# A change to a kernel

A Trainium2 kernel in raw Bass. Each change is traced through the code before it is run; then its result is given, and at the end why.

## The inputs

From the reference program:

~~~python
D_MODEL = 1024
BATCH = 1
SEQ = 1024
DEPTH = 1
N_MIXERS = 2
N_A_LAYERS = (DEPTH + N_MIXERS - 1) // N_MIXERS
N_B_LAYERS = DEPTH // N_MIXERS
A_HEADS = D_MODEL // 128
A_HEAD_DIM = 128
A_V_DIM = 128
Q_RANK = 256
KV_RANK = 256
IDX_HEADS = 8
IDX_DIM = 64
TOPK_MAX = 256
Q_BLOCK = 128
A_IN = Q_RANK + KV_RANK + IDX_DIM + IDX_HEADS
NUM_BUCKETS = 32
MAX_DISTANCE = 128
G_HEADS = 4
G_KD = D_MODEL // 2
G_VD = D_MODEL
G_DK = G_KD // G_HEADS
G_DV = G_VD // G_HEADS
G_RANK = 16
GATE_TAU = 16.0
CHUNK = 64
B_IN = 2 * G_KD + 2 * G_VD + G_RANK
D_FF = 2816
CONV_WIDTH = 3
EPS = 1e-6
N_META = 16
HEAD_DIM = 64
ATTN_HEADS = (D_MODEL // 2) // HEAD_DIM
KV_HEADS = 2
GQA_GROUP = ATTN_HEADS // KV_HEADS
ATTN_WIDTH = ATTN_HEADS * HEAD_DIM
KV_WIDTH = KV_HEADS * HEAD_DIM
LRU_WIDTH = D_MODEL // 2
LRU_BLOCKS = 8
LRU_BLOCK = LRU_WIDTH // LRU_BLOCKS
LRU_C = 8.0
CONV_WIDTH_2 = 4
WINDOW = 128
BLOCK = 128
PAD = BLOCK - N_META
MIX_WIDTH = ATTN_WIDTH + LRU_WIDTH
NEG = -1e30
def setup_inputs(seed=0):
    out = dict(first_inputs(seed))
    for name, value in second_inputs(seed + 1).items():
        if name != "x":
            out[name + "_2"] = value
    return out
def setup_inputs(seed=0):
    import zlib
    import numpy as np
    out = dict(_drawn_inputs(seed))
    spreads = {}
    factors = {'rel_bias': 3.861,
     'a_g_cq': 3.954,
     'g_mix': 2.908,
     'f_conv_b': 4.479,
     'b_a_2': 45.091,
     'b_x_2': 22.216,
     'attn_sinks_2': 8.0}
    for name, (base, spread) in spreads.items():
        noise = np.random.default_rng([zlib.crc32(name.encode()), seed]).standard_normal(out[name].shape)
        drawn = base * np.exp(spread * noise) if base else spread * noise
        out[name] = __import__('jax').numpy.asarray(drawn.astype(out[name].dtype))
    for name, factor in factors.items():
        out[name] = (out[name] * factor).astype(out[name].dtype)
    return out
~~~

## The kernel

This version passes the check below. Parts that the changes do not touch are left out, as marked.

~~~python
from contextlib import ExitStack
from math import ceil, log
import numpy as np
import concourse.bass as bass
from concourse import mybir
P = 128
F32 = mybir.dt.float32
F32R = mybir.dt.float32r
I32 = mybir.dt.int32
ALU = mybir.AluOpType
ACT = mybir.ActivationFunctionType
AX = mybir.AxisListType
# ... lines 13 to 41 left out
    def sb(self, stack, name, shape, dt=F32):
        self.n += 1
        return stack.enter_context(self.nc.sbuf_tensor(f"{name}_{self.n}", shape, dt))
    def sb_right(self, stack, name, shape, dt=F32):
# ... lines 46 to 115 left out
def select_keys(c, d, score, mask):
# ... lines 117 to 130 left out
    with ExitStack() as st:
# ... lines 132 to 134 left out
        names = ("count", "goal", "took", "step", "step_up", "pos", "neg", "sgn", "up", "down", "final", "above", "keep",
# ... lines 136 to 146 left out
        with nc.Block() as block:
# ... lines 148 to 154 left out
            def _(act):
                def count(i):
                    act.wait_ge(cand_s, i + 1)
                    for qt in ON_ACT:
                        nc.scalar.activation(at(junk, qt), at(score, qt), ACT.Sign, bias=one(cand[i % 2], qt),
                                             scale=1.0, accum_out=one(s["count"], qt)).then_inc(act_count, 1)
# ... lines 161 to 172 left out
                for i in range(LAST):
                    count(i)
# ... lines 175 to 183 left out
            def _(dve):
                def count(i):
                    dve.wait_ge(cand_s, i + 1)
                    for qt in on_dve:
                        nc.vector.tensor_scalar(at(junk, qt), at(score, qt), one(cand[i % 2], qt), None, ALU.is_ge,
                                                ALU.add, accum_out=one(s["count"], qt)).then_inc(dve_count, 1)
                def choose(i):
                    dve.wait_ge(dve_count, n_dve * (i + 1))
                    dve.wait_ge(act_count, n_act * (i + 1))
                    nc.vector.tensor_tensor(s["took"][:, :], s["count"][:, :], s["goal"][:, :], ALU.is_ge)\
# ... lines 194 to 223 left out
                dve.sem_inc(cand_s, 1)
                for i in range(LAST):
                    count(i)
# ... lines 227 to 240 left out
                for qt in ON_ACT:
                    op = nc.vector.tensor_scalar(at(junk, qt), at(score, qt), one(s["above"], qt), None, ALU.is_ge,
                                                 ALU.add, accum_out=one(s["count"], qt))
                op.then_inc(above_s, 1)
                dve.wait_ge(above_s, 1)
                nc.vector.tensor_scalar(s["took"][:, negated], s["count"][:, negated], float(TOPK), None, ALU.is_ge)\
# ... lines 247 to 263 left out
            def _(pool):
# ... lines 265 to 271 left out
                def next_pair(i):
                    then(nc.gpsimd.tensor_tensor(raised[i % 2][:, :], cand[i % 2][:, :], s["up"][:, :], ALU.mult))
                    then(nc.gpsimd.tensor_tensor(cand[(i + 1) % 2][:, :], cand[i % 2][:, :], s["down"][:, :], ALU.mult))
                    pool.sem_inc(next_s, 1)
# ... lines 276 to 281 left out
                pool.sem_inc(next_s, 1)
# ... lines 283 to 305 left out
                for i in range(FIRST_BIT, LAST):
# ... lines 307 to 316 left out
                    pool.sem_inc(next_s, 1)
# ... lines 318 to 346 left out
def front(c, d, work, first, idx):
# ... lines 348 to 392 left out
    A, B, C, S = pair
# ... lines 394 to 423 left out
    with st, nc.Block() as block:
# ... lines 425 to 490 left out
        def _(pe):
            def total(of, src, to, need, count):
                pe.wait_ge(need, count)
# ... lines 494 to 699 left out
        def _(dve):
# ... lines 701 to 718 left out
            def shift_kv_weights():
# ... lines 720 to 729 left out
                dve.sem_inc(shifted_s, 1)
# ... lines 731 to 832 left out
                        query(h + 1)
                        if h == 0:
                            dve.wait_ge(spread_s, 3)
                            dve.wait_ge(tkv_s, 2)
                            norm(tkv[0], 0, 3, A, ckv_n)
                            norm(tkv[1], 1, 4, A, ckv_n)
                    if h == 0 and 3 <= i < 5:
                        dve.wait_ge(ckv_hi_s, i - 2)
                        dve.wait_ge(ckv_n, i - 2)
                        low(tkv[i - 3], i - 3, "g_ckv", ckv_hi, ckv_lo, ckv_lo_s)
            dve.wait_ge(ckv_lo_s, 2)
    return cq_hi, cq_lo, ckv_hi, ckv_lo, mask, window, score
def attention(c, d, cq_hi, cq_lo, ckv_hi, ckv_lo, mask, window, o, wo_raw):
    nc = c.nc
    SCALE = HD ** -0.5
    EARLY = 6
    ROUNDS, TILES, AHEAD = HEADS // 2, 2 * QT, 2
    NEAR, PROBS, PT, HALVES = 4, 4, 2, 2
    with ExitStack() as st:
        raw = c.sb(st, "wh_raw", [P, 6 * P])
        w_hi = c.sb(st, "wh_hi", [P, 4 * P], F32R)
        w_lo = c.sb(st, "wh_lo", [P, 4 * P], F32R)
        w_v = c.sb(st, "wh_v", [P, 2 * P])
        ckv = c.sb(st, "ckv", [P, 2, T])
        proj_hi = [c.sb(st, f"proj_hi{b}", [P, 2, T], F32R) for b in range(2)]
        proj_lo = [c.sb(st, f"proj_lo{b}", [P, 2, T], F32R) for b in range(2)]
        proj_v = [c.sb(st, f"proj_v{b}", [P, T]) for b in range(2)]
        near = [c.sb(st, f"near{i}", [P, 2 * P]) for i in range(NEAR)]
        prob = [c.sb(st, f"prob{i}", [P, T]) for i in range(PROBS)]
        pt = [c.sb(st, f"pt{i}", [P, T]) for i in range(PT)]
        top_far, top, neg_top, total, inv = (c.sb(st, n, [P, QT]) for n in ("top_far", "top", "neg_top", "total", "inv"))
        ring = [c.ps(st, f"ring{i}", [P, 2, 512]) for i in range(2)]
        turned = c.ps(st, "turned", [P, T])
        out = [c.ps(st, f"head_out{i}", [P, 512]) for i in range(HALVES)]
        wo_loaded, w_loaded, w_hi_s, w_lo_s, full, free, proj_hi_s = (c.sem(n) for n in (
            "wo_first_loaded", "wh_loaded", "wh_hi", "wh_lo", "ring_full", "ring_free", "proj_hi_done"))
        near_s, far_top_s, neg_s, exp_s, inv_s, prob_s, turned_s, pt_s, pv_s, out_s, ckv_s = (
            c.sem(n) for n in ("near_done", "far_top_done", "neg_top_done", "exp_done", "inv_done",
                               "prob_done", "turned_done", "pt_done", "pv_done", "out_copied", "ckv_summed"))
        order = [(0, "proj", n) for n in range(3)]
        for hh in range(2):
            for qt in range(QT):
                if hh == 0 and qt == EARLY:
                    order += [(1, "proj", n) for n in range(3)]
                order.append((hh, "logits", qt))
        place = {use: u for u, use in enumerate(order)}
        PER = len(order)
        def tile(i, hh, qt):
            return i * (2 * QT) + (QT * hh + qt)
        def parts(qt):
            return max(0, (qt - 1) * P), (P if qt == 0 else 0)
        def rounds(eng, body):
            with eng.Fori(0, ROUNDS - 1) as i:
                body(i, False)
            body(ROUNDS - 1, True)
        def ahead(i, m, last, project, logits):
            if m >= TILES:
                if last:
                    return
                i, m = i + 1, m - TILES
            if m in (0, EARLY):
                project(i, int(m == EARLY))
            logits(i, m // QT, m % QT)
        with nc.Block() as block:
            @block.sync
            def _(sp):
                sp.dma_start(raw[:, :], d["w_heads"][0]).then_inc(w_loaded, 16)
                with sp.Fori(1, HEADS) as h:
                    sp.wait_ge(w_lo_s, h)
                    sp.dma_start(raw[:, :], d["w_heads"][h]).then_inc(w_loaded, 16)
                for n in range(2):
                    sp.dma_start(wo_raw[n][:, :], d["a_w_o"][n]).then_inc(wo_loaded, 16)
                sp.wait_ge(wo_loaded, 32)
            @block.gpsimd
            def _(pool):
                def weights(i, hh):
                    pool.wait_ge(w_hi_s, i * 2 + (hh + 1))
                    nc.gpsimd.tensor_tensor(w_lo[:, :], raw[:, 0:4 * P], f32(w_hi[:, :]), ALU.subtract)\
                        .then_inc(w_lo_s, 1)
                count = pool.alloc_register("near_count")
# ... lines 913 to 920 stand in the diff
                                            mask[:, mask_at(qt) + before:mask_at(qt + 1)], ALU.subtract)\
                        .then_inc(near_s, 1)
                def body(i, last):
                    for m in range(TILES):
                        if m == 2:
                            weights(i, 1)
                        if m == 10 and not last:
                            weights(i + 1, 0)
                        near_part(i, m // QT, m % QT)
                for k in range(2):
                    nc.gpsimd.tensor_tensor(ckv[:, k, :], f32(ckv_hi[:, k, :]), f32(ckv_lo[:, k, :]), ALU.add)\
                        .then_inc(ckv_s, 1)
                weights(0, 0)
                rounds(pool, body)
            @block.tensor
            def _(pe):
                def project(i, hh):
                    for n in range(3):
                        project_one(i, hh, n)
                def project_one(i, hh, n):
                    u = place[hh, "proj", n]
                    if n == 0:
                        pe.wait_ge(w_lo_s, i * 2 + (hh + 1))
                    pe.wait_ge(free, i * PER + (u + 1))
                    if n == 2:
                        for j in range(QT):
                            for k in range(2):
                                mm = nc.tensor.matmul(ring[u % 2][:, j // 4, (j % 4) * P:(j % 4 + 1) * P],
                                                      ckv[:, k, j * P:(j + 1) * P], w_v[:, k * P:(k + 1) * P],
                                                      start=(k == 0), stop=(k == 1))
                        mm.then_inc(full, 1)
                        return
                    x_hi, x_lo = (cq_hi, cq_lo) if n == 0 else (ckv_hi, ckv_lo)
                    for j in range(2):
                        for k in range(2):
                            ks = slice((2 * n + k) * P, (2 * n + k + 1) * P)
                            s = slice(j * 512, (j + 1) * 512)
                            mm = three_products(nc, ring[u % 2][:, j, :], w_hi[:, ks], w_lo[:, ks],
                                                x_hi[:, k, s], x_lo[:, k, s], k == 0, k == 1)
                    mm.then_inc(full, 1)
                def logits(i, hh, qt):
                    u = place[hh, "logits", qt]
                    pe.wait_ge(free, i * PER + (u + 1))
                    q = slice(qt * P, (qt + 1) * P)
                    for s0 in range(0, (qt + 1) * P, 512):
                        s = slice(s0, min(s0 + 512, (qt + 1) * P))
                        mm = three_products(nc, ring[u % 2][:, s0 // 512, 0:s.stop - s0], proj_hi[hh][:, 0, q],
                                            proj_lo[hh][:, 0, q], proj_hi[hh][:, 1, s], proj_lo[hh][:, 1, s],
# ... lines 969 to 975 stand in the diff
                                                 c.ident[:, :])
                    mm.then_inc(turned_s, 1)
                def times_v(i, hh, qt):
                    pe.wait_ge(pt_s, tile(i, hh, qt) + 2)
                    if qt % 4 == 0:
                        pe.wait_ge(out_s, i * 4 + (2 * hh + qt // 4 + 1))
                    for j in range(qt + 1):
                        s = slice(j * P, (j + 1) * P)
                        mm = nc.tensor.matmul(out[qt // 4][:, (qt % 4) * P:(qt % 4 + 1) * P], proj_v[hh][:, s],
                                              pt[qt % PT][:, s], start=(j == 0), stop=(j == qt))
                    mm.then_inc(pv_s, 1)
                def body(i, last):
                    for m in range(TILES):
                        ahead(i, m + AHEAD, last, project, logits)
                        turn(i, m // QT, m % QT)
                        if m:
                            times_v(i, (m - 1) // QT, (m - 1) % QT)
                    times_v(i, 1, QT - 1)
                pe.wait_ge(ckv_s, 2)
                for m in range(AHEAD):
                    ahead(0, m, False, project, logits)
                rounds(pe, body)
            @block.scalar
            def _(act):
                def weights(i, hh):
                    act.wait_ge(w_loaded, i * 32 + 16 * (hh + 1))
                    nc.scalar.copy(w_v[:, :], raw[:, 4 * P:6 * P])
                    nc.scalar.copy(w_hi[:, :], raw[:, 0:4 * P]).then_inc(w_hi_s, 1)
                def project(i, hh):
                    for n in range(2):
                        u = place[hh, "proj", n]
                        act.wait_ge(full, i * PER + (u + 1))
                        nc.scalar.activation(proj_hi[hh][:, n, :].rearrange("p (a b) -> p a b", a=2),
                                             ring[u % 2][:, :, :], ACT.Copy, scale=SCALE if n == 0 else 1.0)\
                            .then_inc(proj_hi_s, 1)
                    act.wait_ge(full, i * PER + (place[hh, "proj", 2] + 1))
                    if hh == 0:
                        weights(i, 1)
# ... lines 1014 to 1020 stand in the diff
                                         accum_out=total[:, qt:qt + 1]).then_inc(exp_s, 1)
                def copy_turned(i, hh, qt):
                    act.wait_ge(turned_s, tile(i, hh, qt) + (1 + PROBS))
                    act.wait_ge(pv_s, tile(i, hh, qt) + 1)
                    w = (qt + 1) * P
                    nc.scalar.copy(pt[qt % PT][:, 0:w], turned[:, 0:w]).then_inc(pt_s, 1)
                def output(i, hh, half):
                    act.wait_ge(pv_s, tile(i, hh, 4 * half + 4) + PT)
                    nc.scalar.copy(o[:, bass.ds(i * 2 + hh, 1), half * 512:(half + 1) * 512]
                                   .rearrange("p a n -> p (a n)"), out[half][:, :]).then_inc(out_s, 1)
                def body(i, last):
                    for m in range(TILES):
                        if (m + AHEAD) % TILES in (0, EARLY) and not (last and m + AHEAD == TILES):
                            if m + AHEAD < TILES:
                                project(i, 1)
                            else:
                                project(i + 1, 0)
                        copy_turned(i, m // QT, m % QT)
                        ahead(i, m + AHEAD, last, lambda i, hh: None, exp)
                        if m in (5, 9, 13):
                            output(i, (m - 2) // QT, (m - 2) % QT // 4)
                    output(i, 1, 1)
                act.sem_inc(out_s, HALVES)
                weights(0, 0)
                for m in range(AHEAD):
                    ahead(0, m, False, project, exp)
                rounds(act, body)
                act.wait_ge(out_s, HALVES * (HEADS + 1))
            @block.vector
            def _(dve):
                def project(i, hh):
                    for n in range(2):
                        u = place[hh, "proj", n]
                        dve.wait_ge(proj_hi_s, i * 4 + (2 * hh + n + 1))
                        to = proj_lo[hh][:, n, :].rearrange("p (a b) -> p a b", a=2)
                        top_part = f32(proj_hi[hh][:, n, :]).rearrange("p (a b) -> p a b", a=2)
                        nc.vector.scalar_tensor_tensor(to, ring[u % 2][:, :, :], SCALE if n == 0 else 1.0, top_part,
                                                       ALU.mult, ALU.subtract).then_inc(free, 1)
                    u = place[hh, "proj", 2]
                    dve.wait_ge(full, i * PER + (u + 1))
                    nc.vector.tensor_copy(proj_v[hh][:, :].rearrange("p (a b) -> p a b", a=2), ring[u % 2][:, :, :])\
                        .then_inc(free, 1)
                def logits(i, hh, qt):
                    u = place[hh, "logits", qt]
                    before, j0 = parts(qt)
                    w = (qt + 1) * P
                    src = ring[u % 2][:, :, :].rearrange("p a b -> p (a b)")
                    dve.wait_ge(full, i * PER + (u + 1))
                    first = -BIG
                    dve.reg_mov(count, tile(i, hh, qt) + 1)
                    dve.wait_ge(free, 2)
                    dve.wait_ge(near_s, count)
                    dve.wait_ge(turned_s, count)
                    if before:
                        nc.vector.tensor_tensor_reduce(prob[qt % PROBS][:, 0:before], src[:, 0:before],
                                                       mask[:, mask_at(qt):mask_at(qt) + before], 1.0, -BIG,
                                                       ALU.subtract, ALU.max, top_far[:, qt:qt + 1])\
                            .then_inc(far_top_s, 1)
                        first = top_far[:, qt:qt + 1]
                        dve.reg_mov(count, i * (2 * (QT - 2)) + ((QT - 2) * hh + qt - 1))
                        dve.wait_ge(free, 2)
                        dve.wait_ge(far_top_s, count)
                    nc.vector.tensor_tensor_reduce(prob[qt % PROBS][:, before:w], src[:, before:w],
                                                   near[qt % NEAR][:, j0:2 * P], 1.0, first,
                                                   ALU.add, ALU.max, top[:, qt:qt + 1]).then_inc(free, 1)
                    dve.wait_ge(free, i * PER + (u + 1 + 2))
                    nc.vector.tensor_scalar(neg_top[:, qt:qt + 1], top[:, qt:qt + 1], -1.0, None, ALU.mult)\
                        .then_inc(neg_s, 1)
                def normalize(i, hh, qt):
                    w = (qt + 1) * P
                    dve.wait_ge(exp_s, tile(i, hh, qt) + 1)
                    nc.vector.reciprocal(inv[:, qt:qt + 1], total[:, qt:qt + 1]).then_inc(inv_s, 1)
                    dve.wait_ge(inv_s, tile(i, hh, qt) + 1)
                    nc.vector.tensor_scalar(prob[qt % PROBS][:, 0:w], prob[qt % PROBS][:, 0:w], inv[:, qt:qt + 1], None,
# ... lines 1095 to 1101 stand in the diff
                def body(i, last):
                    for m in range(TILES):
                        ahead(i, m + AHEAD, last, project, logits)
                        if m + 1 < TILES:
                            normalize(i, (m + 1) // QT, (m + 1) % QT)
                        elif not last:
                            normalize(i + 1, 0, 0)
                for m in range(AHEAD):
                    ahead(0, m, False, project, logits)
                normalize(0, 0, 0)
                rounds(dve, body)
class OutWeights:
    def __init__(self, c, st, d):
        self.c, self.d = c, d
        self.raw = [c.sb(st, f"o_raw{h}", [P, KT * P]) for h in range(2)]
        self.hi = [c.sb(st, f"o_hi{h}", [P, KT * P], F32R) for h in range(2)]
        self.lo = [c.sb(st, f"o_lo{h}", [P, KT * P], F32R) for h in range(2)]
    def signals(self):
        self.loaded, self.hi_s, self.lo_s = (self.c.sem(n) for n in ("wo_first_loaded", "wo_first_hi", "wo_first_lo"))
    def sync(self, sp):
        for n in range(2):
            sp.dma_start(self.raw[n][:, :], self.d["w_out_2"][n]).then_inc(self.loaded, 16)
    def scalar(self, act):
        act.wait_ge(self.loaded, 32)
        for n in range(2):
            self.c.nc.scalar.copy(self.hi[n][:, :], self.raw[n][:, :]).then_inc(self.hi_s, 1)
    def gpsimd(self, pool):
        for n in range(2):
            pool.wait_ge(self.hi_s, n + 1)
            self.c.nc.gpsimd.tensor_tensor(self.lo[n][:, :], self.raw[n][:, :], f32(self.hi[n][:, :]), ALU.subtract)\
                .then_inc(self.lo_s, 1)
        pool.wait_ge(self.lo_s, 2)
P1, P2, P7, P6, P5, P3, P4 = range(7)
RAW_KIND = (P1, P2, P4)
EARLY = 8
SIZES_1, SIZES_2 = (3, 7), (4, 5, 6)
DOWN_1 = (P1, P2, P7, P6, P5, P3, P4)
DOWN_2 = (P1, P2, P7, P6, P5, P3, P4)
BLOCK = {P1: 0, P2: 2, P7: 6, P6: 5, P5: 4, P3: 3, P4: 7}
class Units:
    def __init__(self, n_up, sizes, down_order, pool_until):
        self.n_up, self.sizes, self.down_order, self.pool_until = n_up, sizes, down_order, pool_until
        self.up = [(x, i) for x in range(EARLY) for i in (P1, P2)]
        self.up += [(x, i) for x in range(n_up) for i in range(7) if x >= EARLY or i > P2]
        self.first_down = len(self.up)
        self.down, self.place, self.pairs, first = [], {}, [], 0
        for q, size in enumerate(sizes):
            self.pairs.append(range(first, first + size))
            for j in range(size):
                self.place[n_up + first + j] = (q, j)
            self.down += [(n_up + p, i) for i in down_order for p in self.pairs[-1]]
            first += size
        self.all = self.up + self.down
        self.at = {key: n for n, key in enumerate(self.all)}
        pool = dve = 0
        self.low, self.combined = [], {}
        for n, (w, i) in enumerate(self.all):
            if self.on_pool(n):
                pool += 1
                self.low.append(pool)
            else:
                dve += 1
                self.low.append(dve)
            if i not in RAW_KIND:
                self.combined[n] = len(self.combined) + 1
    def on_pool(self, n):
        return n < self.pool_until and self.all[n][1] in RAW_KIND
    def down_at(self, q, i, j):
        return self.at[(self.n_up + self.pairs[q][j], i)]
    def step(self, n):
        w, i = self.all[n]
        return 7 * self.place[w][0] + self.down_order.index(i)
def mixer_out_ffn(c, d, work, xs, first_out):
    nc = c.nc
    HALF, PAIRS, N = KT // 2, FF2 // 2, 2 * KT
    LAST = PAIRS - 1
    units = Units(PAIRS, SIZES_2, DOWN_2, 7 * PAIRS)
    UP, ALL = units.first_down, len(units.all)
    GROUPS, ENDS = len(SIZES_2), len(SIZES_2) - 1
    with ExitStack() as st:
        def at(name, offset, shape, dt=F32):
# ... lines 1183 to 1316 left out
        with nc.Block() as block:
# ... lines 1318 to 1673 left out
            def _(act):
# ... lines 1675 to 1702 left out
                def weights_high(n):
# ... lines 1704 to 1708 left out
                    if i in (P1, P2) and w < EARLY:
                        if w == 0:
                            act.wait_ge(first_loaded, 16)
                        else:
                            buffer, f = EARLY_AT[w]
                            act.wait_ge(raw_s[buffer][f], 16 * EARLY_AT[1:w + 1].count((buffer, f)))
# ... lines 1715 to 1926 left out
            def _(dve):
# ... lines 1928 to 1942 left out
                def residual(a, k, count):
# ... lines 1944 to 1947 left out
                    dve.wait_ge(mixed, count)
# ... lines 1949 to 2309 left out
def shift_conv(nc, dve, out, src, width, taps, bias, sem, count):
    n = len(taps)
    nc.vector.tensor_scalar(out[:, 0:width], src[:, 0:width], taps[n - 1], bias, ALU.mult, ALU.add).then_inc(sem, 1)
    for back in range(1, n):
        dve.wait_ge(sem, count + back)
# ... lines 2315 to 2385 left out
    def at(self, name, offset, shape, dt=F32):
# ... lines 2387 to 2390 left out
def middle(c, d, work, xs, mixer, places, wo_raw):
# ... lines 2392 to 2400 left out
    with ExitStack() as st:
# ... lines 2402 to 2540 left out
        with nc.Block() as block:
# ... lines 2542 to 2980 left out
            def _(act):
# ... lines 2982 to 2989 left out
                def weights_high(n):
# ... lines 2991 to 2995 left out
                    if i in (P1, P2) and w < EARLY:
                        if w == 0:
                            act.wait_ge(first_loaded, 16)
                        else:
                            buffer, f = EARLY_AT[w]
                            act.wait_ge(raw_s[buffer][f], 16 * EARLY_AT[1:w + 1].count((buffer, f)))
# ... lines 3002 to 3037 left out
                def part_high(i, kk, count):
                    act.wait_ge(full_s, count)
# ... lines 3040 to 3336 left out
            def _(dve):
# ... lines 3338 to 3567 left out
                def fold_total(kind, a, first, tiles, count):
                    if tiles[0] == 0:
                        dve.wait_ge(back[2 * a + first // HALF], 16 * HALF)
                        dve.wait_ge(folded, count)
# ... lines 3572 to 3904 left out
def window_attention(c, q_hi, q_lo, kv, o, first_out):
# ... lines 3906 to 3909 left out
    UNITS, AHEAD, PROBS = 2 * QT, 2, 4
    with ExitStack() as st:
# ... lines 3912 to 3927 left out
        s_s, top_s, neg_s, exp_s, sum_s, prob_s, t_s, pt_s, pv_s, out_s = (c.sem(n) for n in (
# ... lines 3929 to 3932 left out
        with nc.Block() as block:
# ... lines 3934 to 3959 left out
            def _(pe):
# ... lines 3961 to 3981 left out
                def turn(n):
                    pe.wait_ge(prob_s, n // 2 + 1)
# ... lines 3984 to 4014 left out
            def _(act):
# ... lines 4016 to 4026 left out
                def exp(m):
                    act.wait_ge(neg_s, 2 * m + 2)
# ... lines 4029 to 4058 left out
            def _(dve):
# ... lines 4060 to 4066 left out
                def logits(m):
# ... lines 4068 to 4078 left out
                    nc.vector.tensor_scalar(neg_top[:, cols], top[:, cols], -1.0, None, ALU.mult).then_inc(neg_s, 1)
                    nc.vector.tensor_tensor(sink_m[:, cols], sinks, top[:, cols], ALU.subtract).then_inc(neg_s, 1)
                def normalize(m):
# ... lines 4082 to 4091 left out
                    op.then_inc(prob_s, 1)
# ... lines 4093 to 4200 left out
~~~

## The check

Each version is built for the chip and then run in the instruction-level simulator with its race detector on. The run must end, and the outputs must be finite and agree with the reference within bounds. A version can fail by a data race, a semaphore race, a deadlock, NaN or inf, wrong values, a read of memory that it has not written, or a refusal by the build. The simulator fills memory that was never written with NaN and refuses most reads of bytes that still belong to an earlier tile. The race detector takes semaphore waits and drains, with what follows from them, as order. Queue order serves between TensorE's matmuls and transposes, except in the row-tile case below; on another engine it does not order a compute instruction's write after an earlier compute instruction's read, whatever the distance. It also counts as data races, when nothing orders them, two engines on one PSUM bank and 32-partition quadrant, reads included; two matmuls from different row tiles of one tiling mode into one bank and quadrant; and two Pool instructions in which different Q7 cores both read or both write the same 16 partitions, the cores being counted from each operand's start partition. A wait on an engine's compute instruction covers its earlier compute instructions. Most reads of SBUF or PSUM bytes last written under another tensor's name are refused, padding included.

## Change 1, to the kernel above

~~~diff
--- before.py
+++ after.py
@@ -913,8 +913,8 @@
                 def near_part(i, hh, qt):
                     before, j0 = parts(qt)
                     pool.reg_mov(count, tile(i, hh, qt) + 1)
-                    pool.wait_ge(neg_s, NEAR)
-                    pool.wait_ge(neg_s, count)
+                    pool.wait_ge(prob_s, 1 + NEAR)
+                    pool.wait_ge(prob_s, count)
                     nc.gpsimd.tensor_tensor(near[qt % NEAR][:, j0:2 * P],
                                             window[:, bass.ds(i * 2 + hh, 1), j0:2 * P]
                                             .rearrange("p a j -> p (a j)"),
@@ -969,7 +969,7 @@
                                             True, True)
                     mm.then_inc(full, 1)
                 def turn(i, hh, qt):
-                    pe.wait_ge(prob_s, tile(i, hh, qt) + 1)
+                    pe.wait_ge(prob_s, tile(i, hh, qt) + (2 + NEAR))
                     pe.wait_ge(pt_s, tile(i, hh, qt) + 1)
                     for j in range(qt + 1):
                         mm = nc.tensor.transpose(turned[:, j * P:(j + 1) * P], prob[qt % PROBS][:, j * P:(j + 1) * P],
@@ -1014,7 +1014,7 @@
                     elif not isinstance(i, int):
                         weights(i + 1, 0)
                 def exp(i, hh, qt):
-                    act.wait_ge(neg_s, tile(i, hh, qt) + (1 + NEAR))
+                    act.wait_ge(neg_s, tile(i, hh, qt) + 1)
                     w = (qt + 1) * P
                     nc.scalar.activation(prob[qt % PROBS][:, 0:w], prob[qt % PROBS][:, 0:w], ACT.Exp,
                                          bias=neg_top[:, qt:qt + 1], scale=1.0,
@@ -1095,7 +1095,7 @@
                                             ALU.mult).then_inc(prob_s, 1)
                 count = dve.alloc_register("logits_count")
                 dve.sem_inc(free, 2)
-                dve.sem_inc(neg_s, NEAR)
+                dve.sem_inc(prob_s, 1 + NEAR)
                 dve.sem_inc(pv_s, PT)
                 dve.sem_inc(turned_s, PROBS)
                 dve.sem_inc(pt_s, 1)
~~~

### Trace

1. Hunks in order.
   - `near_part` on Pool: both waits move from `neg_s` (`NEAR`, then `count`) to `prob_s` (`1 + NEAR`, then `count`). They guard `near[qt % NEAR]`.
   - `turn` on PE: the `prob_s` threshold goes from t+1 to t+6, with t = `tile(i, hh, qt)`. It guards `prob` and `turned`.
   - `exp` on ACT: the `neg_s` threshold goes from t+5 to t+1.
   - DVE prologue: `dve.sem_inc(neg_s, NEAR)` becomes `dve.sem_inc(prob_s, 1 + NEAR)`.
   - No shape, dtype or allocation changes.

2. Starting values. `neg_s` now starts at 0 and rises by one per `logits`. `prob_s` starts at 5 and rises by one per `normalize`. After `neg` of tile t, `neg_s` = t+1. After `normalize` of tile t, `prob_s` = 5+t+1 = t+6.

3. `exp`: `act.wait_ge(neg_s, tile(i, hh, qt) + 1)`. Tile 0 needs 1, tile 7 needs 8, tile 63 (the last: 4 rounds of 16) needs 64. Each equals the completion of `neg_top` for that same tile, as the old 4+t+1 did. `prob` and `neg_top` are written by DVE before it. This is equivalent.

4. `turn`: `pe.wait_ge(prob_s, tile(i, hh, qt) + (2 + NEAR))` is t+6. Tile 0 needs 6 = 5 + N0 (N is `normalize`, L is `logits`); tile 63 needs 69 = 5+64. Each is exactly the normalize of its own tile, so the transpose reads finished probabilities.

5. DVE order. The prologue runs L0, L1, N0; then `body` at m runs `ahead(i, m + AHEAD, ...)` and then `normalize` of m+1. This gives L0 L1 N0 L2 N1 L3 N2 L4 N3 and so on, with N(k) behind L(k+1).

6. `near` reuse in the middle. Pool writes tile t into slot t%4, last read by L(t-4). Its wait is `prob_s` ≥ t+1, meaning t+1-5 = t-4 normalizes, so N(t-5) is done. N(t-5) is issued after L(t-4), and a wait on a compute instruction covers the engine's earlier compute instructions. At t=5: 6 is needed, N0 is done, and L1, the reader of slot 1, is covered. At t=20: 21 is needed, N15 is done, and L16 is covered. At t=63: 64 is needed, N58 is done, and L59 is covered. The scheme holds wherever N(t-5) exists.

7. First trips. Tiles 0 to 3 write fresh slots; `pool.wait_ge(prob_s, 1 + NEAR)` asks for 5, met by the initial `sem_inc`. Tile 4 has `count` = 5, so both waits ask for 5, still met by the initial `sem_inc`. No N(-1) exists. Tile 4 is qt=4, slot 0, with j0=0, writing `near[0][:, 0:256]`. L0 reads `near[0][:, 128:256]`. The old code asked `neg_s` ≥ 5 = 4 + neg of tile 0, which covered L0.

8. Does something else hold Pool back at tile 4? Before near 2 it runs `weights(0, 1)`, waiting `w_hi_s` ≥ 2. ACT gives that from `project(0, 0)`: `act.wait_ge(full, ... place[hh, "proj", 2] + 1)`, that is `full` ≥ 3, then `weights(i, 1)` with `w_loaded` ≥ 32. The second load needs only `w_lo_s` ≥ 1, from Pool. Projection use 2 on PE needs `free` ≥ 3, which is DVE's first projection drain. L0 waits for `full` ≥ 4, a later use. Nothing in that chain comes from L0. ACT issues `exp` for tile 0 only after `weights(0, 1)`, so it does not help either.

9. The opposite direction: L0 waits `near_s` ≥ 1, which orders it after near 0 only. Tile 4's write and L0's read are therefore unordered both ways. Pool may overwrite slot 0 with tile 4's bias before L0 reads it.

10. Deadlock? Pool tile t needs N(t-5), which needs `exp` t-5 and L(t-5), whose near part was issued earlier on Pool. N(t-5) also sits behind L(t-4) on DVE, whose near part t-4 precedes t on Pool as well. No cycle appears. All `prob_s` increments come from DVE, and the `1 + NEAR` wait comes before the smaller register counts, so no early threshold is met by part of the initial value.

11. Weighing. The threshold shift is right for `exp` and `turn`, and right for `near` from tile 5 on. Tile 4 in the first round loses its guard: `near[0]` is written by Pool with no order against L0 on DVE. The missing order exists on every schedule, so the race detector should report it; wrong values would only be a possible consequence. The forecast is a data race.

Verdict before the run: it fails with a data race (chance of passing: 4 in 100).

### Result

The version failed with a data race.

~~~text
RaceCondition: Single-core race (core 0)
WRITE(near0_210) without proper synchronization with prior op READ(near0_210) which is DVE instruction #354, but this WRITE is only synchronized with DVE instructions through #351.
Prior Instruction I-3989 : DVE TENSOR_TENSOR_REDUCE_ADD_MAX wait:S[turned_done_243]>=R[DVE_logits_count] out=[dt.float32@prob0_214_set:[[1024, 128], [1, 128]], dt.float32@top_221_set:[[8, 128], [1, 1]]] in=[dt.float32@ring1_226_set:[[1024, 128], [1, 128]], dt.float32@near0_210_set+128:[[256, 128], [1, 128]], -320000000000000000000000000000000000000, 1] isa_opcode=174 verify=True op_name=TENSOR_TENSOR_REDUCE_ADD_MAX rd1_en=True subdim=0 shape=CustomDveShape.TTSS imm2=0.0 row=2 perf_max=0 stateful=False 
Current Instruction I-2629 :  PL TensorTensor wait:S[prob_done_242]>=R[Pool_near_count] out=[dt.float32@near0_210_set:[[256, 128], [1, 256]]] in=[dt.float32@bias_window_13_set:R[Pool_tmp_2606][[2048, 128], [1, 256]], dt.float32@key_mask_61_set+1664:[[4608, 128], [1, 256]]] op=AluOpType.subtract  update:S[near_done_237]++1
~~~

## Trying a fix

Step 7 found this: tile 4's Pool write I-2629 of near0 asks prob_done for 5, all prefilled, while tile 0's DVE read I-3989 is #354 and Pool is synchronized only through #351. One credit fewer makes tile 4 wait for N0, issued after that read.

~~~diff
--- before.py
+++ after.py
@@ -914,5 +914,5 @@
                     before, j0 = parts(qt)
                     pool.reg_mov(count, tile(i, hh, qt) + 1)
-                    pool.wait_ge(prob_s, 1 + NEAR)
+                    pool.wait_ge(prob_s, NEAR)
                     pool.wait_ge(prob_s, count)
                     nc.gpsimd.tensor_tensor(near[qt % NEAR][:, j0:2 * P],
@@ -970,5 +970,5 @@
                     mm.then_inc(full, 1)
                 def turn(i, hh, qt):
-                    pe.wait_ge(prob_s, tile(i, hh, qt) + (2 + NEAR))
+                    pe.wait_ge(prob_s, tile(i, hh, qt) + (1 + NEAR))
                     pe.wait_ge(pt_s, tile(i, hh, qt) + 1)
                     for j in range(qt + 1):
@@ -1096,5 +1096,5 @@
                 count = dve.alloc_register("logits_count")
                 dve.sem_inc(free, 2)
-                dve.sem_inc(prob_s, 1 + NEAR)
+                dve.sem_inc(prob_s, NEAR)
                 dve.sem_inc(pv_s, PT)
                 dve.sem_inc(turned_s, PROBS)
~~~

Starting at 4, prob_s reaches t+5 with N(t), which is what turn asks. Pool's t+1 now means N(t-4), issued after L(t-3), so the reader L(t-4) is covered from tile 4 on. The new risk is a cycle, but N(t-4) needs only near parts up to t-3, and the weight steps come before their users. All prob_s increments stay on DVE. A pass is likely. Chance of passing: 94 in 100.

The patched version passed the check.

The pass confirms that tile 4's Pool write now waits for normalize 0, behind the read of tile 0; the patched version was not run on a chip. It cures the fault and keeps the guard on `prob_s`. It gives up one tile of lead for Pool against the failing version. Setting `count` to `tile(i, hh, qt) + 2` and leaving the other lines would be another place to mend, not tested.

## Why change 1 failed

The check decides this: a write and a read of the same bytes by two engines with no order between them race, and a wait on an engine's compute instruction covers its earlier compute instructions. Before the change, the `neg_s` wait for 5 was 4 of credit plus tile 0's own `neg_top`, which follows the read.

The Trainium skill's architecture overview says the engines run independently and unsynced access to the same memory is a real hazard, so a chip could also read tile 4's bias in tile 0 (not run).

The trace in hindsight. The forecast of the trace was right. Steps 7 and 9 decided it and hold: `count` = 5 is met by the initial `sem_inc`, and nothing orders the two accesses. Step 8 was right that the weights chain reaches DVE's projection drain but not `logits` of tile 0. The recount of steps 2 to 6 holds as well. One remark in step 1 is false: the `prob_s` wait in `turn` guards `prob` only, since normalize t follows only the copy of tile t-2 on ACT, and `turned` is guarded by the `pt_s` wait after it. Nothing later in the trace rests on that remark. Step 10's claim of no cycle was cut short by the race in the first run. The patched version ran to its end with a stricter Pool wait, which supports the claim. The 64 tiles rest on `HEADS` being 8, whose definition is left out, but the finding does not need it.

To carry over. When a buffer-reuse wait is moved to another semaphore or its initial credit is changed, recount the first reuse of each slot: unless something else orders the new write after the old reader, the credit alone must not meet that wait, even if every later reuse is covered by issue order.
